# A change to a kernel

A Trainium2 kernel in raw Bass. Each change is traced through the code before it is run; then its result is given, and at the end why.

## The inputs

From the reference program:

~~~python
D_MODEL = 1024
BATCH = 1
SEQ = 512
DEPTH = 2
N_MIXERS = 2
N_RET_LAYERS = (DEPTH + 1) // 2
N_CONV_LAYERS = DEPTH // 2
RET_HEADS = 4
RET_DK = 256
RET_DV = 512
RET_QK = RET_HEADS * RET_DK
RET_V = RET_HEADS * RET_DV
RET_IN = 2 * RET_QK + 2 * RET_V
RET_CHUNK = 128
ROPE_BASE = 10000.0
CONV_WIDTH = 31
MOE_GROUPS = 4
MOE_EXPERTS_PER_GROUP = 8
MOE_EXPERTS = MOE_GROUPS * MOE_EXPERTS_PER_GROUP
MOE_TOPK = 2
MOE_FF = 512
MOE_BLOCK = 128
NORM_EPS = 1e-6
kernel_name = "hybrid_retention_conformer_hmoe"
_drawn_inputs = setup_inputs
def setup_inputs(seed: int = 0) -> dict:
    key = jax.random.key(seed)
    ks = iter(jax.random.split(key, 32))
    D = D_MODEL
    f32 = jnp.float32
    def nrm(shape, scale):
        return jax.random.normal(next(ks), shape, f32) * scale
    x = jax.random.normal(next(ks), (BATCH, SEQ, D), f32)
    offs = jax.random.randint(next(ks), (BATCH, 1), 0, 1024, dtype=jnp.int32)
    positions = (jnp.arange(SEQ, dtype=jnp.int32)[None, :] + offs).astype(jnp.int32)
    return {
        "x": x,
        "positions": positions,
        "norm_mix_g": 1.0 + nrm((DEPTH, D), 0.01),
        "norm_ffn_g": 1.0 + nrm((DEPTH, D), 0.01),
        "ret_w_in": nrm((N_RET_LAYERS, D, RET_IN), D ** -0.5),
        "ret_head_g": 1.0 + nrm((N_RET_LAYERS, RET_V), 0.01),
        "ret_w_out": nrm((N_RET_LAYERS, RET_V, D), RET_V ** -0.5),
        "conv_w_pw1": nrm((N_CONV_LAYERS, D, 2 * D), D ** -0.5),
        "conv_b_pw1": nrm((N_CONV_LAYERS, 2 * D), 0.01),
        "conv_w_dw": nrm((N_CONV_LAYERS, CONV_WIDTH, D), CONV_WIDTH ** -0.5),
        "conv_b_dw": nrm((N_CONV_LAYERS, D), 0.01),
        "conv_ln_g": 1.0 + nrm((N_CONV_LAYERS, D), 0.01),
        "conv_ln_b": nrm((N_CONV_LAYERS, D), 0.01),
        "conv_w_pw2": nrm((N_CONV_LAYERS, D, D), D ** -0.5),
        "conv_b_pw2": nrm((N_CONV_LAYERS, D), 0.01),
        "moe_w_rg": nrm((DEPTH, D, MOE_GROUPS), D ** -0.5),
        "moe_b_rg": nrm((DEPTH, MOE_GROUPS), 0.01),
        "moe_w_re": nrm((DEPTH, D, MOE_EXPERTS), D ** -0.5),
        "moe_b_re": nrm((DEPTH, MOE_EXPERTS), 0.01),
        "moe_w_gate": nrm((DEPTH, MOE_EXPERTS, D, MOE_FF), D ** -0.5),
        "moe_w_up": nrm((DEPTH, MOE_EXPERTS, D, MOE_FF), D ** -0.5),
        "moe_w_down": nrm((DEPTH, MOE_EXPERTS, MOE_FF, D), MOE_FF ** -0.5),
        "final_norm_g": 1.0 + nrm((D,), 0.01),
    }
def setup_inputs(seed=0):
    import zlib
    import numpy as np
    out = dict(_drawn_inputs(seed))
    spreads = {}
    factors = {'ret_head_g': 12.794,
     'conv_b_pw1': 3.908,
     'conv_b_dw': 3.539,
     'conv_ln_g': 33.315,
     'conv_ln_b': 32.31,
     'conv_b_pw2': 21.432,
     'moe_b_rg': 15.118,
     'final_norm_g': 32.057,
     'norm_ffn_g': 5.572,
     'moe_b_re': 4.593}
    for name, (base, spread) in spreads.items():
        noise = np.random.default_rng([zlib.crc32(name.encode()), seed]).standard_normal(out[name].shape)
        drawn = base * np.exp(spread * noise) if base else spread * noise
        out[name] = jnp.asarray(drawn.astype(out[name].dtype))
    for name, factor in factors.items():
        out[name] = (out[name] * factor).astype(out[name].dtype)
    return out
~~~

## The kernel

This version passes the check below. Parts that the changes do not touch are left out, as marked.

~~~python
from contextlib import ExitStack
import numpy as np
import concourse.bass as bass
from concourse import mybir
ALU = mybir.AluOpType
ACT = mybir.ActivationFunctionType
F32 = mybir.dt.float32
F32R = mybir.dt.float32r
I32 = mybir.dt.int32
U32 = mybir.dt.uint32
AX = mybir.AxisListType.X
P = 128
S = 512
D = 1024
NT = S // P
KT = D // P
HEADS, DK, DV = 4, 256, 512
# ... lines 18 to 21 left out
NE = NG * NPG
FF = 512
NL = 2
EPS = 1e-6
BLK = 32
QW = D // 4
GRP = 8
NBLK = 72
BIG = 1.0e6
# ... lines 31 to 36 left out
C_INV, C_QOFF, C_REV4, C_REV32, C_A = 584, 585, 586, 590, 622
C_EYE, NCONST = 630, 662
G_MIX, G_FFN, G_HEAD, B_PW1, B_DW, LN_G, LN_B, W_DW = 0, 16, 32, 48, 64, 72, 80, 88
# ... lines 40 to 49 left out
class Link:
    def __init__(self, eng, sem):
        self.eng, self.sem, self.n = eng, sem, 0
    def sent(self, ins):
        ins.then_inc(self.sem, 1)
        self.n = self.n + 1
    def wait(self):
        self.eng.wait_ge(self.sem, self.n)
    def done(self, ins):
# ... lines 59 to 65 stand in the diff
        def sem(name):
            return ctx.enter_context(nc.semaphore(name))
        def sems(name, n):
            return [sem(f"{name}{i}") for i in range(n)]
        def next_tensor():
            return -(-nc.sbuf_base // 32) * 32
        ps = ctx.enter_context(nc.psum_tensor("ps", [P, 8, 512], F32))
# ... lines 73 to 76 left out
        hT = sb("hT", [P, KT, S])
        area_a_at = next_tensor()
        area_a = sb("area_a", [P, 4096])
        area_b_at = next_tensor()
        area_b = sb("area_b", [P, KT * (S + PAD)])
        area_c_at = next_tensor()
        area_c = sb("area_c", [P, 6144])
        trig_at = next_tensor()
        trig = sb("trig", [P, 2, S])
        const = sb("const", [P, NCONST])
        par = sb("par", [P, NPAR])
        wr = sb("wr", [P, NL, KT, NG + NE])
        bias_2 = sb("bias_2", [P, D])
        bias_r = sb("bias_r", [P, NL, NG + NE])
# ... lines 91 to 99 stand in the diff
        hg = sb("hg", [P, QW])
        hgT = sb("hgT", [P, KT, BLK])
        sg_e = sb("sg_e", [P, P])
        a_e = sb("a_e", [P, P])
        aT_e = sb("aT_e", [P, P])
        def over(name, shape, under, words):
            return nc.alloc_sbuf_tensor_at(name, shape, F32R, offset=under + 4 * words)
# ... lines 107 to 109 left out
        hT_lo = over("hT_lo", [P, KT, S], ring_at, 5 * SLOT)
        oT_hi = over("oT_hi", [P, NT, S], area_a_at, 2048)
        oT_lo = over("oT_lo", [P, NT, S], area_c_at, 2048)
# ... lines 113 to 119 stand in the diff
        ss = small[:, 4:8]
        rt = small[:, 8:12]
        rstd = small[:, 12:16]
        group_exp = small[:, 48:64]
        expert_exp = small[:, 16:20]
# ... lines 125 to 139 left out
        z = area_c[:, 0:4096].rearrange("p (c s) -> p c s", c=KT)
        sig = area_c[:, 4096:5120].rearrange("p (b s) -> p b s", b=2)
        ln_root, ln_scale = sig[:, 0, :], sig[:, 1, :]
# ... lines 143 to 158 stand in the diff
        ranki, blki = room[:, 1816:1824].bitcast(I32), room[:, 1824:1832].bitcast(I32)
# ... lines 160 to 168 stand in the diff
        decay_loaded = sem("decay_loaded")
        par_loaded = sem("par_loaded")
# ... lines 171 to 177 stand in the diff
        root_ready = sem("root_ready")
# ... lines 179 to 185 left out
        combined = sem("combined")
# ... lines 187 to 201 left out
        def both(name):
            return sems(name, NL)
        wts_ready, rstd_ready, logitT_ready, logitT_mm, logit_mm, exp_arg, exp_ready, onehot_ready, rank_mm, cum_ready, spread_ready, idx_mm, idx_ready = (
# ... lines 205 to 217 stand in the diff
            return after_ret[s] + l * (16 * experts + in_conv[s])
# ... lines 219 to 229 left out
        def _(sp):
# ... lines 231 to 233 left out
            sp.dma_start(const[:, :], const_in).then_inc(const_loaded, 16)
# ... lines 235 to 264 left out
            for l in range(NL):
# ... lines 266 to 268 left out
                if l == 0:
                    load_slot(6, w_gu0[l, 2])
                    load_slot(7, w_gu1[l, 2])
# ... lines 272 to 279 stand in the diff
                        s_gu0, s_gu1, s_down = slots_of[n]
                        upto = sp.value_load(cum[0:1, bass.ds(DEPTH * turn + (n - 2), 1)], min_val=1, max_val=NBLK - 1)
# ... lines 282 to 284 left out
                        sp.wait_ge(gu_mm[l], upto)
                        load_slot(s_gu1, gu1_l[bass.ds(e * P, P), :])
                        sp.wait_ge(y_mm[l], upto)
                        load_slot(s_down, down_l[bass.ds(e * P, P), :])
                for e in range(LOOPED, NE):
# ... lines 290 to 293 left out
                    sp.wait_ge(gu_mm[l], upto)
                    load_slot(s_gu1, w_gu1[l, e])
                    sp.wait_ge(y_mm[l], upto)
                    load_slot(s_down, w_down[l, e])
                if l == 0:
                    total = sp.value_load(cum[0:1, NE:NE + 1], min_val=NE, max_val=NBLK - 1)
                    last = sp.value_load(cum[0:1, NE - 1:NE], min_val=1, max_val=NBLK - 1)
                    for j in range(4):
                        if j == 2:
                            sp.wait_ge(y_mm[l], last)
# ... lines 304 to 313 stand in the diff
                        load_slot(n, w_pw2[n])
# ... lines 315 to 334 left out
        def _(pool):
            def split_lo(n, place, s, at):
                pool.wait_ge(hi_ready, n + 1)
                nc.gpsimd.tensor_tensor(w_lo[:, place, :], ring[:, s, at:at + 512],
                                        w_hi[:, place, :].bitcast(F32), ALU.subtract).then_inc(lo_ready, 1)
            with pool.Fori(0, HEADS) as h:
# ... lines 341 to 353 stand in the diff
                            pool.wait_ge(z_ready, 2)
                            nc.gpsimd.tensor_tensor(z_sum, z[:, 0, :], z[:, 1, :], ALU.add).then_inc(z_summed, 1)
                            for c in (2, 3):
                                pool.wait_ge(z_ready, c + 1)
                                pool.wait_ge(z_summed, c - 1)
# ... lines 359 to 389 stand in the diff
            def norm_roots(n, x_ready):
                for i in range(NT):
                    x_ready(i)
                    link.done(nc.scalar.activation(xn[:, i, :], x[:, i, :], ACT.Square, accum_out=ss[:, i:i + 1]))
                    nc.scalar.activation(rt[:, i:i + 1], ss[:, i:i + 1], ACT.Sqrt, bias=eps,
                                         scale=1.0 / D).then_inc(root_ready, 1)
            def split_hi(n, place, s, at):
                act.wait_ge(tile_used, n + 1)
                nc.scalar.copy(w_hi[:, place, :], ring[:, s, at:at + 512]).then_inc(hi_ready, 1)
            def norm_hi(n, m, gain):
                for k in range(KT):
                    act.wait_ge(hT_mm, KT * n + k + 1)
                    nc.scalar.activation(hT_hi[:, k, :], ps[:, k, :], ACT.Copy,
                                         scale=par[:, gain + k:gain + k + 1]).then_inc(hThi_ready, 1)
            def turned_x(n):
                for k in range(0, KT, 2):
                    act.wait_ge(hT_mm, KT * n + k + 1)
                    nc.scalar.copy(hT[:, k, :], ps[:, k, :]).then_inc(hT_even, 1)
# ... lines 408 to 412 left out
            def expert_blocks(l):
                act.wait_ge(exp_arg[l], 1)
                nc.scalar.activation(group_exp, group_exp, ACT.Exp).then_inc(exp_ready[l], 1)
                act.wait_ge(exp_arg[l], 2)
# ... lines 417 to 434 stand in the diff
            for h in range(HEADS):
# ... lines 436 to 441 left out
                if h == 0:
# ... lines 443 to 447 left out
                    link.wait()
                    nc.scalar.activation(x_rt, x_ss, ACT.Sqrt, bias=eps, scale=1.0 / D).then_inc(x_root_ready, 1)
# ... lines 450 to 528 left out
        def _(pe):
# ... lines 530 to 549 left out
            def product(number, bank, weights_stand, operand=None, begin=True, last=True, tiles=range(TILES),
                        split=None, turned=None, done=None):
                tokens = operand or (hT_hi, hT_lo)
                for k in tiles:
# ... lines 554 to 562 left out
                    for m in range(4):
                        cols = slice(m * P, (m + 1) * P)
                        start, stop = begin and k == tiles[0], last and k == tiles[-1]
                        if weights_stand:
                            ins = three(ps[:, bank + m, :], [t[:, cols] for t in w], [t[:, row, :] for t in tokens],
                                        start, stop)
                        else:
                            ins = three(ps[:, bank + m, :], [t[:, row, cols] for t in tokens], w, start, stop)
                        if done is not None and k == tiles[-1] and m < 3:
                            ins.then_inc(done, 1)
                    ins.then_inc(tile_used, 1)
            def pick_rows(l, t):
                pe.wait_ge(rows_known[l], t + 1)
                if not (isinstance(t, int) and t == 0):
# ... lines 577 to 583 stand in the diff
            def turn_block(l, t):
                pe.wait_ge(staged[l], t + 1)
                for c in range(2):
                    last = nc.tensor.transpose(ps[:, 1, c * P:(c + 1) * P], hg[:, c * P:(c + 1) * P], ident)
                last.then_inc(t1_mm[l], 1)
            def route(l):
# ... lines 590 to 607 left out
                for i in range(NT):
# ... lines 609 to 620 stand in the diff
                pe.wait_ge(hgT_ready[l], t + 1)
                for n, (s, done) in enumerate(((s_gu0, gu_half), (s_gu1, gu_mm))):
                    pe.wait_ge(slot_loaded[s], 16 * turn + (expert_base(l, s) + 16))
                    for k in range(KT // 2):
                        for g in range(4):
                            last = nc.tensor.matmul(ps[32 * g:32 * g + 32, 2, 0:256], hgT[:, n * (KT // 2) + k, :],
                                                    gate_up[n][:, k, :, g * P:(g + 1) * P],
# ... lines 628 to 634 stand in the diff
                pe.wait_ge(aT_ready[l], t + 1)
# ... lines 636 to 645 stand in the diff
                        slots = slots_of[n]
                        first = pe.value_load(cum[0:1, bass.ds(DEPTH * turn + n, 1)], min_val=0, max_val=NBLK - 2)
                        after = pe.value_load(cum[0:1, bass.ds(DEPTH * turn + (n + 1), 1)], min_val=1, max_val=NBLK - 1)
                        with pe.Fori(first, after) as t:
                            one_block(l, t, turn, *slots)
                for e in range(LOOPED, NE):
                    first = pe.value_load(cum[0:1, e:e + 1], min_val=0, max_val=NBLK - 2)
# ... lines 653 to 658 stand in the diff
                pe.wait_ge(x_loaded[i], 16)
# ... lines 660 to 700 left out
                                turned=(4 * h if n == 0 else None))
# ... lines 702 to 707 stand in the diff
                    pe.wait_ge(u_ready, 2 * j - 2)
# ... lines 709 to 711 left out
            for m in range(ROUNDS):
                pe.wait_ge(u_ready, (6, 8)[m])
                for n in range(WIDTH - HELD[m]):
                    if n == 0 or n == DIAGS:
                        pe.wait_ge(diag_ready, KT if n == 0 else KT + 4)
                    for c in range(4):
                        for r in range(4):
                            rows, cols = square(r, c)
# ... lines 720 to 723 left out
                for c in range(4):
                    for r in range(4):
                        rows, cols = square(r, c)
                        last = nc.tensor.matmul(ps[cols, 4 * m + r, :], const[rows, C_EYE:C_EYE + BLK],
                                                held[m][rows, c, :], start=False, stop=True,
                                                tile_position=(32 * r, 32 * c))
# ... lines 730 to 748 left out
        def _(dve):
# ... lines 750 to 774 left out
            def first_max(l, scores, best, rev, n, oh, ready=None):
# ... lines 776 to 779 left out
                ins = V.tensor_tensor(oh, eq[:, :, 0:n], pick[:, :].unsqueeze(2).to_broadcast(shape), ALU.is_equal)
# ... lines 781 to 784 left out
            def know_rows(l, t):
                first = isinstance(t, int) and t == 0
                if not first:
                    dve.wait_ge(rows_known[l], t)
                    dve.wait_ge(pick_mm[l], t)
                dve.wait_ge(hot_step[l], 2 * t + 1)
                V.tensor_tensor(both_hot[:, :, :], const[:, C_MOD:C_MOD + BLK].unsqueeze(1).to_broadcast([P, 8, BLK]),
                                pos[:, :].unsqueeze(2).to_broadcast([P, 8, BLK]), ALU.is_equal) \
                    .then_inc(hot_step[l], 1)
                dve.wait_ge(hot_step[l], 2 * t + 2)
                V.tensor_tensor(block_rows[:, :, :], both_hot[:, 0:NT, :], both_hot[:, NT:2 * NT, :], ALU.add) \
                    .then_inc(rows_known[l], 1)
                V.tensor_scalar(pos[:, :], pos[:, :], -float(BLK), None, ALU.add).then_inc(hot_step[l], 1)
            def turned_block(l, t, gain):
                dve.wait_ge(t1_mm[l], t + 1)
                for c in range(2):
                    ins = V.tensor_tensor(
                        hgT[:, :, :].rearrange("p (q c) s -> p c q s", c=2)[:, c],
                        ps[:, 1, c * P:(c + 1) * P].rearrange("p (q s) -> p q s", q=4),
                        par[:, gain:gain + KT].rearrange("p (q c) -> p c q", c=2)[:, c].unsqueeze(2)
                        .to_broadcast([P, 4, BLK]), ALU.mult)
                ins.then_inc(hgT_ready[l], 1)
            def stage(l, t):
# ... lines 808 to 814 stand in the diff
                dve.wait_ge(logit_mm[l], 1)
# ... lines 816 to 820 left out
                link.wait()
# ... lines 822 to 833 left out
                link.wait()
# ... lines 835 to 840 left out
                link.done(V.scalar_tensor_tensor(out=le[:, :, :], in0=oh[:, 0:NT, :], scalar=-3.0 * FAR,
                                                 in1=le[:, :, :], op0=ALU.mult, op1=ALU.add))
# ... lines 843 to 848 stand in the diff
                link.done(V.tensor_scalar(blocks[:, :], count[:, :], 1.0, None, ALU.max))
                link.done(V.tensor_tensor_scan(upto[:, :], blocks[:, :], blocks[:, :], 0.0, ALU.add, ALU.bypass))
# ... lines 851 to 860 left out
                V.scalar_tensor_tensor(out=pos[:, :], in0=base[:, :], scalar=float(BLK), in1=rank[:, :],
                                       op0=ALU.mult, op1=ALU.add).then_inc(hot_step[l], 1)
                know_rows(l, 0)
                link.done(V.tensor_copy(ranki[:, :], rank[:, :]))
                link.done(V.tensor_single_scalar(blki[:, :], ranki[:, :], 5, ALU.arith_shift_right))
# ... lines 866 to 918 stand in the diff
            V.memset(small[:, 0:4], EPS).then_inc(pad_zero, 1)
            link.done(V.memset(cum[:, 0:1], 0))
            dve.wait_ge(par_loaded, 16)
            norm_lo(0, 0, G_MIX)
            V.sem_inc(x_added, 8)
# ... lines 924 to 948 left out
            with dve.Fori(0, HEADS // 2) as pair:
                for odd in range(2):
# ... lines 951 to 969 left out
                    for i in range(NT):
# ... lines 971 to 974 left out
                        V.scalar_tensor_tensor(out=sg[:, i, :], in0=ps[:, B + i, :], scalar=rstd[:, i:i + 1],
                                               in1=sg[:, i, :], op0=ALU.mult, op1=ALU.mult).then_inc(on_ready, 1)
# ... lines 977 to 982 left out
                    for m in range(8):
# ... lines 984 to 986 left out
                        V.tensor_tensor(x[:, i, n * 512:(n + 1) * 512], x[:, i, n * 512:(n + 1) * 512], ps[:, (A if n else B) + i, :],
                                        ALU.add).then_inc(x_added, 1)
            dve.wait_ge(x_added, 8 * HEADS + 8)
# ... lines 990 to 997 stand in the diff
            link.sent(V.memset(uT[:, :, 0:PAD], 0.0))
            for n, lot in ((0, range(KT)), (DIAGS, range(4, KT))):
                for c in lot:
# ... lines 1001 to 1003 left out
                    V.tensor_tensor(dst, const[:, C_EYE:C_EYE + BLK].unsqueeze(1).to_broadcast([P, many, BLK]),
                                    par[:, at:at + many].unsqueeze(2).to_broadcast([P, many, BLK]),
                                    ALU.mult).then_inc(diag_ready, 1)
            link.wait()
            def glu(j):
                for c in (2 * j, 2 * j + 1):
                    dve.wait_ge(sig_ready, c + 1)
                    V.scalar_tensor_tensor(out=uT[:, c, PAD:PAD + S], in0=ps[:, 4 * (j % 2) + c % 2, :],
                                           scalar=par[:, B_PW1 + c:B_PW1 + c + 1], in1=sig[:, c % 2, :],
                                           op0=ALU.add, op1=ALU.mult).then_inc(u_ready, 1)
            glu(0)
            taps = steps = 0
            for m in range(ROUNDS):
                for pair in range(2):
# ... lines 1018 to 1020 left out
                    for k in range(HELD[m]):
                        for c in (2 * pair, 2 * pair + 1):
                            steps = steps + 1
# ... lines 1024 to 1054 left out
            def scale_z(k):
                V.tensor_tensor(z[:, k, :], z[:, k, :], ln_scale, ALU.mult).then_inc(zn_ready, 1)
# ... lines 1057 to 1064 left out
            for n in range(2):
                for i in range(NT):
# ... lines 1067 to 1070 left out
                    V.tensor_tensor(x[:, i, n * 512:(n + 1) * 512], x[:, i, n * 512:(n + 1) * 512],
                                    ps[:, 4 * n + i, :], ALU.add).then_inc(x2_added, 1)
# ... lines 1073 to 1083 stand in the diff
    c[:, C_ID:C_ID + P] = np.eye(P)
    c[:, C_TRI:C_TRI + P] = p[:, None] < p[None, :]
# ... lines 1086 to 1090 left out
    c[:, C_EYE:C_EYE + BLK] = p[:, None] % BLK == np.arange(BLK)[None, :]
    c[:, C_REV4:C_REV4 + NG] = NG - np.arange(NG)
# ... lines 1093 to 1099 stand in the diff
        decay[h] = np.where(gap >= 0, (1.0 - 2.0 ** (-5.0 - h)) ** np.maximum(gap, 0), 0.0) * DK ** -0.5
    return c, decay.astype(np.float32)
def kernel(**inputs):
# ... lines 1103 to 1105 left out
    const, decay = shape_constants()
# ... lines 1107 to 1115 left out
    def slots(w):
        n = w.shape[1]
        return w.reshape(KT, P, n, 512).transpose(2, 1, 0, 3).reshape(n, P, SLOT)
    def tiled(w):
        rows, cols = w.shape[2:]
# ... lines 1121 to 1124 left out
    arrays = {
# ... lines 1126 to 1129 left out
        "w_out": a["ret_w_out"][0].reshape(HEADS, 4, P, D).transpose(0, 2, 1, 3).reshape(HEADS, P, SLOT),
        "w_pw1": slots(a["conv_w_pw1"][0].reshape(D, 2, 4, 2 * P).transpose(0, 2, 1, 3).reshape(D, 4, 4 * P)),
# ... lines 1132 to 1138 stand in the diff
    aps = [nc.dram_tensor(n, arrays[n].shape, mybir.dt.from_np(arrays[n].dtype), kind="ExternalInput").ap()
# ... lines 1140 to 1144 left out
~~~

## The check

Each version is built for the chip and then run in the instruction-level simulator with its race detector on. The run must end, and the outputs must be finite and agree with the reference within bounds. A version can fail by a data race, a semaphore race, a deadlock, NaN or inf, wrong values, a read of memory that it has not written, or a refusal by the build. The simulator fills memory that was never written with NaN and refuses most reads of bytes that still belong to an earlier tile.

## Change 1, to the kernel above

~~~diff
--- before.py
+++ after.py
@@ -59,7 +59,7 @@
         self.sent(ins)
         self.wait()
 def program(nc, x_in, pos_in, const_in, decay_in, par_in, w_qk, w_v, w_g, w_out, w_pw1, w_pw2, b_pw2,
-            w_router, b_router, w_gu0, w_gu1, w_down, g_final, out):
+            w_router, b_router, w_gu0, w_gu1, w_down, g_final, tok_in, out):
     with ExitStack() as ctx:
         def sb(name, shape, dt=F32):
             return ctx.enter_context(nc.sbuf_tensor(name, shape, dt))
@@ -91,9 +91,11 @@
         small = sb("small", [P, 64])
         counting = sb("counting", [P, 2, P], F32R)
         cum = sb("cum", [P, NE + 2], I32)
-        idx = sb("idx", [P, NBLK], I32)
-        idx_s = sb("idx_s", [P, GRP], I32)
-        wts = sb("wts", [P, 2, NT])
+        slots = sb("slots", [P, 2 * NBLK])
+        slot_now = sb("slot_now", [P, 1])
+        coef = sb("coef", [P, 3, 8])
+        wts_hi = sb("wts_hi", [P, 8], F32R)
+        wts = sb("wts", [P, 8])
         pos = sb("pos", [P, 2 * NT])
         both_hot = sb("both_hot", [P, 2 * NT, BLK])
         block_rows = sb("block_rows", [P, NT, BLK])
@@ -113,7 +115,10 @@
         route_at = 4096
         onehot_r = over("onehot_r", [P, (NT * 2 + 1) * NE], area_c_at, route_at + 1152)
         slot_hot_r = over("slot_hot_r", [P, 8, P], trig_at, 0)
-        block_hot_r = over("block_hot_r", [P, 8, NBLK], area_c_at, route_at)
+        block_hot_r = over("block_hot_r", [P, 3, 8, NBLK], area_c_at, route_at)
+        y_hi = over("y_hi", [P, QW], area_c_at, route_at)
+        y_lo = over("y_lo", [P, QW], area_c_at, route_at + QW)
+        slot_tok = over("slot_tok", [P, S], area_c_at, route_at + 2 * QW)
         ident = const[:, C_ID:C_ID + P]
         ones = const[:, C_ONE:C_ONE + P]
         eps = small[:, 0:1]
@@ -143,16 +148,13 @@
         z_sum = area_c[:, 5120:5632]
         held = [z[:, 4:8, :], ring[:, 2, 0:2048].rearrange("p (c s) -> p c s", c=4)]
         z_squares = area_a[:, :].rearrange("p (c s) -> p c s", c=KT)
-        ytile = [area_a[:, 0:2048], area_a[:, 2048:4096],
-                 hT[:, 0:4, :].rearrange("p k s -> p (k s)"), hT[:, 4:8, :].rearrange("p k s -> p (k s)")]
-        room = area_c[:, route_at:route_at + GRP * QW]
+        room = area_c[:, route_at:route_at + 2048]
         logitsT = area_c[0:NG + NE, route_at:route_at + S]
         logits = room[:, 512:656].rearrange("p (i e) -> p i e", i=NT)
         le = room[:, 656:784].rearrange("p (i e) -> p i e", i=NT)
         eq = room[:, 784:912].rearrange("p (i e) -> p i e", i=NT)
-        block_hot = room[:, 576:1152].rearrange("p (j b) -> p j b", j=8)
-        work = room[:, 1440:1696].rearrange("p (j e) -> p j e", j=8)
-        table = room[:, 1696:1696 + NBLK]
+        block_hot = room[:, 1152:1728].rearrange("p (j b) -> p j b", j=8)
+        work = room[:, 0:256].rearrange("p (j e) -> p j e", j=8)
         group_hot = room[:, 1768:1784].rearrange("p (i g) -> p i g", i=NT)
         pick, best, second, gate = (room[:, 1784 + 4 * n:1788 + 4 * n] for n in range(4))
         rank, base = room[:, 1800:1808], room[:, 1808:1816]
@@ -160,9 +162,8 @@
         count, blocks, upto = room[:, 1832:1864].bitcast(I32), room[:, 1864:1896], room[:, 1896:1928]
         places = [ring[:, n, :] for n in range(NSLOT)] + \
             [area_c[:, 0:SLOT], area_b[:, 0:SLOT], hT[:, :, :].rearrange("p k s -> p (k s)")]
-        gfin = trig[:, :, :].rearrange("p a s -> p (a s)")
-        y_out = area_c[:, 4096:4096 + GRP * QW].rearrange("p (b c) -> p b c", b=GRP)
-        y_dram = [nc.dram_tensor(f"y_dram{l}", [8 * S, QW], F32, kind="Internal").ap() for l in range(NL)]
+        gfin = bias_2[:, :]
+        tok_number = trig[:, 0, :]
         slot_loaded = sems("slot_loaded", 3 * DEPTH)
         x_loaded = sems("x_loaded", NT)
         const_loaded = sem("const_loaded")
@@ -171,7 +172,6 @@
         router_loaded = sem("router_loaded")
         pos_loaded = sem("pos_loaded")
         gfin_loaded = sem("gfin_loaded")
-        y_loaded = [sems(f"y_loaded{l}_", NT) for l in range(NL)]
         out_stored = sem("out_stored")
         dve_link = sem("dve_link")
         act_link = sem("act_link")
@@ -205,13 +205,11 @@
             both(n) for n in ("wts_ready", "rstd_ready", "logitT_ready", "logitT_mm", "logit_mm", "exp_arg", "exp_ready", "onehot_ready", "rank_mm", "cum_ready",
                               "spread_ready", "idx_mm", "idx_ready"))
         hot_step, rows_known, pick_mm, staged = (both(n) for n in ("hot_step", "rows_known", "pick_mm", "staged"))
-        scattered_lo, scattered_hi, y_free, rows_out = (
-            both(n) for n in ("scattered_lo", "scattered_hi", "y_free", "rows_out"))
+        tok_loaded, slot_known, tok_hot, y_split, y_rounded, first_mm, second_mm, added = (
+            both(n) for n in ("tok_loaded", "slot_known", "tok_hot", "y_split", "y_rounded", "first_mm", "second_mm", "added"))
         gu_half = both("gu_half")
-        idx_copied, t1_mm, hgT_ready, gu_mm, silu_ready, act_ready, t2_mm, aT_ready, \
-            y_mm, y_ready = (
-                both(n) for n in ("idx_copied", "t1_mm", "hgT_ready", "gu_mm",
-                                  "silu_ready", "act_ready", "t2_mm", "aT_ready", "y_mm", "y_ready"))
+        t1_mm, hgT_ready, gu_mm, silu_ready, act_ready, t2_mm, aT_ready, y_mm = (
+            both(n) for n in ("t1_mm", "hgT_ready", "gu_mm", "silu_ready", "act_ready", "t2_mm", "aT_ready", "y_mm"))
         after_ret = [64, 64, 64, 64, 0, 0, 0, 0, 0]
         def expert_base(l, s):
             experts = len(range(s // 3, NE, DEPTH))
@@ -272,8 +270,9 @@
                 sp.wait_ge(logitT_mm[l], 1)
                 load_slot(8, w_down[l, 2])
                 sp.wait_ge(cum_ready[l], 1)
+                sp.wait_ge(idx_mm[l], 1)
+                sp.dma_start(tok_number, tok_in.partition_broadcast(P)).then_inc(tok_loaded[l], 16)
                 if l == 1:
-                    sp.wait_ge(idx_mm[l], 1)
                     sp.dma_start(gfin, g_final.partition_broadcast(P)).then_inc(gfin_loaded, 16)
                 with sp.Fori(1, LOOPED // DEPTH) as turn:
                     for n in range(DEPTH):
@@ -304,10 +303,6 @@
                         else:
                             sp.wait_ge(gu_mm[l], last if j < 2 else total)
                         load_slot(j, w_pw1[j])
-                sp.wait_ge(rows_out[l], 1)
-                for i in range(NT):
-                    sp.dma_start(ytile[i], y_dram[l].rearrange("(t r) c -> t (r c)", r=8)[i * P:(i + 1) * P, :]) \
-                        .then_inc(y_loaded[l][i], 16)
                 if l == 0:
                     for n in range(2):
                         sp.wait_ge(lo_ready, ret_tiles + (n + 1) * TILES)
@@ -341,13 +336,7 @@
                 for s in range(4):
                     for k in range(TILES):
                         split_lo(4 * TILES * h + (s * TILES + k), k % NWT, s, tile_column(s == 3, k))
-            scatter_bound = pool.to_reg(8 * S - 1)
             for l in range(NL):
-                def scatter(b):
-                    pool.indirect_dma_start(
-                        y_dram[l], bass.IndirectOffsetOnAxis(ap=idx_s[:, b:b + 1].bitcast(U32), axis=0),
-                        y_out[:, b, :], None, bounds_check=scatter_bound, oob_is_err=False) \
-                        .then_inc((scattered_lo if b < GRP // 2 else scattered_hi)[l], 16)
                 if l == 1:
                     for n in range(pw1_tiles + 2 * TILES):
                         if n == pw1_tiles + NWT:
@@ -359,31 +348,17 @@
                                 nc.gpsimd.tensor_tensor(z_sum, z_sum, z[:, c, :], ALU.add).then_inc(z_summed, 1)
                         split_lo(ret_tiles + n, n % NWT, n // TILES % 4, tile_column(False, n % TILES))
                 pool.wait_ge(idx_ready[l], 1)
-                pool.sem_inc(y_free[l], GRP)
-                total = pool.value_load(cum[0:1, NE:NE + 1], min_val=NE, max_val=NBLK - GRP)
-                steps = pool.value_load(cum[0:1, NE + 1:NE + 2], min_val=NE // GRP - 1, max_val=NBLK // GRP - 2)
-                with pool.Fori(0, steps) as g:
-                    pool.tensor_copy(idx_s[:, :], idx[:, bass.ds(GRP * g, GRP)]).then_inc(idx_copied[l], 1)
-                    pool.wait_ge(idx_copied[l], g + 1)
-                    for b in range(GRP):
-                        pool.wait_ge(y_ready[l], GRP * g + (b + 1))
-                        pool.nop(nofuse=True)
-                        scatter(b)
-                        if b == GRP - 2:
-                            pool.wait_ge(scattered_lo[l], 8 * GRP * g + 8 * GRP)
-                            pool.sem_inc(y_free[l], GRP // 2)
-                    pool.wait_ge(scattered_hi[l], 8 * GRP * g + 8 * GRP)
-                    pool.sem_inc(y_free[l], GRP // 2)
-                pool.tensor_copy(idx_s[:, :], idx[:, bass.ds(GRP * steps, GRP)]).then_inc(idx_copied[l], 1)
-                pool.wait_ge(idx_copied[l], steps + 1)
-                for b in range(GRP):
-                    pool.wait_ge(y_ready[l], GRP * steps + (b + 1))
+                pool.wait_ge(tok_loaded[l], 16)
+                total = pool.value_load(cum[0:1, NE:NE + 1], min_val=NE, max_val=NBLK - 1)
+                with pool.Fori(0, total) as t:
+                    pool.wait_ge(tok_hot[l], t + 1)
                     pool.nop(nofuse=True)
-                    scatter(b)
-                pool.wait_ge(scattered_lo[l], 8 * GRP * steps + 8 * GRP)
-                pool.wait_ge(scattered_hi[l], 8 * GRP * steps + 8 * GRP)
-                pool.wait_ge(pick_mm[l], total + 2)
-                pool.sem_inc(rows_out[l], 1)
+                    pool.tensor_copy(slot_now[:, :], slots[:, bass.ds(t, 1)]).then_inc(slot_known[l], 1)
+                    pool.wait_ge(slot_known[l], t + 1)
+                    pool.wait_ge(second_mm[l], t + 1)
+                    pool.nop(nofuse=True)
+                    nc.gpsimd.tensor_scalar(slot_tok[:, :], tok_number, slot_now[:, 0:1], None,
+                                            ALU.is_equal).then_inc(tok_hot[l], 1)
         @block.scalar
         def _(act):
             link = Link(act, act_link)
@@ -417,18 +392,16 @@
                 nc.scalar.activation(expert_exp, expert_exp, ACT.Exp).then_inc(exp_ready[l], 1)
                 act.wait_ge(cum_ready[l], 1)
                 total = act.value_load(cum[0:1, NE:NE + 1], min_val=NE, max_val=NBLK - 1)
-                act.wait_ge(wts_ready[l], 1)
+                act.wait_ge(idx_ready[l], 1)
                 with act.Fori(0, total) as t:
                     act.wait_ge(gu_mm[l], t + 1)
                     nc.scalar.activation(sg_e[:, :], ps[:, 2, 0:P], ACT.Silu).then_inc(silu_ready[l], 1)
                     act.wait_ge(t2_mm[l], t + 1)
                     nc.scalar.copy(aT_e[:, :], ps[:, 3, 0:P]).then_inc(aT_ready[l], 1)
                     act.wait_ge(y_mm[l], t + 1)
-                    act.wait_ge(y_free[l], t + 1)
-                    nc.scalar.copy(area_c[:, bass.ds((t % GRP) * QW + 4096, QW)], ps[:, 4, 0:QW]) \
-                        .then_inc(y_ready[l], 1)
-                act.wait_ge(y_ready[l], total)
-                act.sem_inc(y_ready[l], GRP)
+                    act.wait_ge(second_mm[l], t + 1)
+                    nc.scalar.activation(y_hi[:, :], ps[:, 3, P:P + QW], ACT.Copy,
+                                         scale=slots[:, bass.ds(t + NBLK, 1)]).then_inc(y_rounded[l], 1)
             act.dma_start(par[:, :], par_in).then_inc(par_loaded, 16)
             act.wait_ge(par_loaded, 16)
             norm_hi(0, 0, G_MIX)
@@ -577,7 +550,7 @@
                     pe.wait_ge(staged[l], t)
                 for i in range(NT):
                     for g in range(4):
-                        last = nc.tensor.matmul(ps[32 * g:32 * g + 32, 6, 0:QW], block_rows[:, i, :],
+                        last = nc.tensor.matmul(ps[32 * g:32 * g + 32, 0, 0:QW], block_rows[:, i, :],
                                                 xn[:, i, g * QW:(g + 1) * QW],
                                                 start=(i == 0), stop=(i == NT - 1), tile_position=(0, 32 * g))
                 last.then_inc(pick_mm[l], 1)
@@ -609,12 +582,21 @@
                     pe.wait_ge(xn_ready, 4 * (2 * l) + i + 1)
                 pick_rows(l, 0)
                 turn_block(l, 0)
-                pick_rows(l, 1)
                 pe.wait_ge(spread_ready[l], 1)
                 for j in range(8):
-                    last = nc.tensor.matmul(ps[:, 7, 0:NBLK], slot_hot_r[:, j, :], block_hot_r[:, j, :],
-                                            start=(j == 0), stop=(j == 7))
+                    last = nc.tensor.matmul(ps[:, 7, 0:3 * NBLK].rearrange("p (q b) -> p q b", q=3), slot_hot_r[:, j, :],
+                                            block_hot_r[:, :, j, :], start=(j == 0), stop=(j == 7))
                 last.then_inc(idx_mm[l], 1)
+            def put_rows(half, bank, done):
+                for i in range(2):
+                    cols = slice((2 * half + i) * P, (2 * half + i + 1) * P)
+                    for n, part in enumerate((y_hi, y_lo)):
+                        for g in range(4):
+                            rows = slice(32 * g, 32 * g + 32)
+                            last = nc.tensor.matmul(ps[:, bank + g, i * QW:(i + 1) * QW], slot_tok[rows, cols],
+                                                    part[rows, :], start=(i == 0 and n == 0), stop=(i == 1 and n == 1),
+                                                    tile_position=(32 * g, 0))
+                last.then_inc(done, 1)
             def one_block(l, t, turn, s_gu0, s_gu1, s_down):
                 gate_up = [places[s].rearrange("p (k w f) -> p k w f", k=KT // 2, w=2) for s in (s_gu0, s_gu1)]
                 down = places[s_down].rearrange("p (k d) -> p k d", k=4)
@@ -628,7 +610,11 @@
                                                     start=(n == 0 and k == 0), stop=(n == 1 and k == KT // 2 - 1),
                                                     tile_position=(0, 32 * g))
                     last.then_inc(done[l], 1)
-                pick_rows(l, t + 2)
+                pe.wait_ge(y_split[l], t + 1)
+                pe.wait_ge(tok_hot[l], t + 1)
+                pe.wait_ge(added[l], 4 * t + 4)
+                put_rows(0, 4, first_mm[l])
+                pick_rows(l, t + 1)
                 pe.wait_ge(act_ready[l], t + 1)
                 nc.tensor.transpose(ps[:, 3, 0:P], a_e[:, :], ident).then_inc(t2_mm[l], 1)
                 turn_block(l, t + 1)
@@ -636,10 +622,12 @@
                 pe.wait_ge(slot_loaded[s_down], 16 * turn + (expert_base(l, s_down) + 16))
                 for k in range(4):
                     for g in range(4):
-                        last = nc.tensor.matmul(ps[32 * g:32 * g + 32, 4, 0:256], aT_e[:, k * BLK:(k + 1) * BLK],
+                        last = nc.tensor.matmul(ps[32 * g:32 * g + 32, 3, P:P + QW], aT_e[:, k * BLK:(k + 1) * BLK],
                                                 down[:, k, g * 256:(g + 1) * 256],
                                                 start=(k == 0), stop=(k == 3), tile_position=(0, 32 * g))
                 last.then_inc(y_mm[l], 1)
+                pe.wait_ge(added[l], 4 * t + 6)
+                put_rows(1, 4, second_mm[l])
             def experts(l):
                 with pe.Fori(0, LOOPED // DEPTH) as turn:
                     for n in range(DEPTH):
@@ -653,6 +641,12 @@
                     after = pe.value_load(cum[0:1, e + 1:e + 2], min_val=1, max_val=NBLK - 1)
                     with pe.Fori(first, after) as t:
                         one_block(l, t, e // DEPTH, *slots_of[e % DEPTH])
+                total = pe.value_load(cum[0:1, NE:NE + 1], min_val=NE, max_val=NBLK - 1)
+                pe.wait_ge(y_split[l], total + 1)
+                pe.wait_ge(tok_hot[l], total + 1)
+                pe.wait_ge(added[l], 4 * total + 4)
+                put_rows(0, 4, first_mm[l])
+                put_rows(1, 0, second_mm[l])
             pe.sem_inc(tile_used, NWT)
             pe.wait_ge(const_loaded, 16)
             for i in range(NT):
@@ -702,6 +696,7 @@
             turn_x(x_added, 8 * HEADS + 8)
             route(0)
             experts(0)
+            pe.wait_ge(combined, NT)
             turn_norm(2)
             for j in range(4):
                 if j >= 2:
@@ -808,7 +803,7 @@
                 if not (isinstance(t, int) and t == 0):
                     dve.wait_ge(t1_mm[l], t)
                 dve.wait_ge(pick_mm[l], t + 1)
-                V.tensor_copy(hg[:, :], ps[:, 6, 0:QW]).then_inc(staged[l], 1)
+                V.tensor_copy(hg[:, :], ps[:, 0, 0:QW]).then_inc(staged[l], 1)
             def route(l, gain):
                 dve.wait_ge(logitT_mm[l], 1)
                 V.tensor_copy(logitsT, ps[0:NG + NE, 0, :]).then_inc(logitT_ready[l], 1)
@@ -843,6 +838,17 @@
                 link.done(V.tensor_reduce(second[:, :], le[:, :, :], AX, ALU.max))
                 V.tensor_tensor(expert_exp, second[:, :], best[:, :], ALU.subtract).then_inc(exp_arg[l], 1)
                 first_max(l, le[:, :, :], second[:, :], rev, NE, oh_r[:, NT:2 * NT, :], onehot_ready[l])
+                dve.wait_ge(exp_ready[l], 2)
+                link.done(V.tensor_reduce(gate[:, :], group_exp.rearrange("p (i g) -> p i g", i=NT), AX, ALU.add))
+                link.done(V.reciprocal(gate[:, :], gate[:, :]))
+                link.done(V.tensor_scalar(second[:, :], expert_exp, 1.0, None, ALU.add))
+                link.done(V.reciprocal(second[:, :], second[:, :]))
+                link.done(V.tensor_tensor(wts[:, 0:NT], second[:, :], gate[:, :], ALU.mult))
+                link.done(V.tensor_tensor(wts[:, NT:2 * NT], wts[:, 0:NT], expert_exp, ALU.mult))
+                link.done(V.tensor_copy(wts_hi[:, :], wts[:, :]))
+                link.sent(V.tensor_copy(coef[:, 1, :], wts_hi[:, :].bitcast(F32)))
+                link.sent(V.tensor_tensor(coef[:, 2, :], wts[:, :], wts_hi[:, :].bitcast(F32), ALU.subtract))
+                link.done(V.tensor_copy(coef[:, 0, :], const[:, C_A:C_A + 8]))
                 dve.wait_ge(rank_mm[l], 1)
                 link.done(V.tensor_scalar(count[:, :], ps[:, 5, 8 * NE:9 * NE], BLK - 1.0, None, ALU.add))
                 link.done(V.tensor_single_scalar(count[:, :], count[:, :], 5, ALU.arith_shift_right))
@@ -866,53 +872,61 @@
                 link.done(V.tensor_single_scalar(ranki[:, :], ranki[:, :], BLK - 1, ALU.bitwise_and))
                 link.done(V.tensor_copy(rank[:, :], ranki[:, :]))
                 link.done(V.tensor_tensor(base[:, :], base[:, :], blki[:, :], ALU.add))
-                link.sent(V.tensor_tensor(block_hot[:, :, :],
+                link.done(V.tensor_tensor(block_hot[:, :, :],
                                           const[:, C_IOTA:C_IOTA + NBLK].unsqueeze(1).to_broadcast([P, 8, NBLK]),
                                           base[:, :].unsqueeze(2).to_broadcast([P, 8, NBLK]), ALU.is_equal))
-                stage(l, 0)
-                know_rows(l, 1)
-                turned_block(l, 0, gain)
                 link.sent(V.tensor_tensor(slot_hot_r[:, :, :],
                                           const[:, C_MOD:C_MOD + P].unsqueeze(1).to_broadcast([P, 8, P]),
                                           rank[:, :].unsqueeze(2).to_broadcast([P, 8, P]), ALU.is_equal))
-                link.wait()
-                V.tensor_tensor(block_hot_r[:, :, :], block_hot[:, :, :],
-                                const[:, C_A:C_A + 8].unsqueeze(2).to_broadcast([P, 8, NBLK]), ALU.mult) \
+                stage(l, 0)
+                link.sent(V.tensor_tensor(block_hot_r[:, 0], block_hot[:, :, :],
+                                          coef[:, 0, :].unsqueeze(2).to_broadcast([P, 8, NBLK]), ALU.mult))
+                turned_block(l, 0, gain)
+                link.done(V.tensor_tensor(block_hot_r[:, 1], block_hot[:, :, :],
+                                          coef[:, 1, :].unsqueeze(2).to_broadcast([P, 8, NBLK]), ALU.mult))
+                V.tensor_tensor(block_hot_r[:, 2], block_hot[:, :, :],
+                                coef[:, 2, :].unsqueeze(2).to_broadcast([P, 8, NBLK]), ALU.mult) \
                     .then_inc(spread_ready[l], 1)
-                stage(l, 1)
-                know_rows(l, 2)
+                know_rows(l, 1)
                 dve.wait_ge(idx_mm[l], 1)
-                link.done(V.tensor_scalar(table, ps[:, 7, 0:NBLK], 0.0, BIG, ALU.is_equal, ALU.mult))
-                link.done(V.tensor_tensor(table, table, ps[:, 7, 0:NBLK], ALU.add))
-                V.tensor_scalar(idx[:, :], table, 4.0, const[:, C_QOFF:C_QOFF + 1],
-                                ALU.mult, ALU.add).then_inc(idx_ready[l], 1)
-                dve.wait_ge(exp_ready[l], 2)
-                link.done(V.tensor_reduce(gate[:, :], group_exp.rearrange("p (i g) -> p i g", i=NT), AX, ALU.add))
-                link.done(V.reciprocal(gate[:, :], gate[:, :]))
-                link.done(V.tensor_scalar(second[:, :], expert_exp, 1.0, None, ALU.add))
-                link.done(V.reciprocal(second[:, :], second[:, :]))
-                link.done(V.tensor_tensor(wts[:, 0, :], second[:, :], gate[:, :], ALU.mult))
-                V.tensor_tensor(wts[:, 1, :], wts[:, 0, :], expert_exp, ALU.mult).then_inc(wts_ready[l], 1)
-            def expert_blocks(l, gain):
+                link.done(V.tensor_copy(slots[:, NBLK:2 * NBLK], ps[:, 7, 2 * NBLK:3 * NBLK]))
+                link.sent(V.tensor_tensor(slots[:, NBLK:2 * NBLK], slots[:, NBLK:2 * NBLK], ps[:, 7, NBLK:2 * NBLK],
+                                          ALU.add))
+                link.done(V.tensor_copy(slots[:, 0:NBLK], ps[:, 7, 0:NBLK]))
+                V.sem_inc(idx_ready[l], 1)
+                link.sent(V.tensor_scalar(y_hi[:, :], const[:, 0:QW], 0.0, None, ALU.mult))
+                link.sent(V.tensor_scalar(y_lo[:, :], const[:, 0:QW], 0.0, None, ALU.mult))
+                link.done(V.tensor_scalar(slot_tok[:, :], const[:, 0:S], 0.0, None, ALU.mult))
+                V.sem_inc(y_split[l], 1)
+                V.sem_inc(tok_hot[l], 1)
+                V.sem_inc(added[l], 4)
+            def add_tile(i, bank):
+                return V.tensor_tensor(x[:, i, :].rearrange("p (g c) -> p g c", g=4),
+                                       x[:, i, :].rearrange("p (g c) -> p g c", g=4),
+                                       ps[:, bank:bank + 4, i % 2 * QW:(i % 2 + 1) * QW], ALU.add)
+            def expert_blocks(l, gain, n):
                 total = dve.value_load(cum[0:1, NE:NE + 1], min_val=NE, max_val=NBLK - 1)
                 with dve.Fori(0, total) as t:
                     dve.wait_ge(silu_ready[l], t + 1)
                     V.tensor_tensor(a_e[:, :], sg_e[:, :], ps[:, 2, P:2 * P], ALU.mult).then_inc(act_ready[l], 1)
-                    dve.wait_ge(gu_mm[l], t + 1)
+                    dve.wait_ge(first_mm[l], t + 1)
+                    add_tile(0, 4).then_inc(added[l], 1)
+                    stage(l, t + 1)
+                    add_tile(1, 4).then_inc(added[l], 1)
                     turned_block(l, t + 1, gain)
-                    stage(l, t + 2)
-                    know_rows(l, t + 3)
-            def combine(l, n):
-                dve.wait_ge(wts_ready[l], 1)
-                for i in range(NT):
-                    dve.wait_ge(y_loaded[l][i], 16)
-                    for k in range(2):
-                        ins = V.scalar_tensor_tensor(out=x[:, i, :], in0=ytile[i][:, k * D:(k + 1) * D],
-                                                     scalar=wts[:, k, i:i + 1], in1=x[:, i, :],
-                                                     op0=ALU.mult, op1=ALU.add)
-                        if k == 0:
-                            link.done(ins)
-                    ins.then_inc(combined, 1)
+                    know_rows(l, t + 2)
+                    dve.wait_ge(y_rounded[l], t + 1)
+                    V.scalar_tensor_tensor(out=y_lo[:, :], in0=ps[:, 3, P:P + QW],
+                                           scalar=slots[:, bass.ds(t + NBLK, 1)], in1=y_hi[:, :].bitcast(F32),
+                                           op0=ALU.mult, op1=ALU.subtract).then_inc(y_split[l], 1)
+                    dve.wait_ge(second_mm[l], t + 1)
+                    add_tile(2, 4).then_inc(added[l], 1)
+                    add_tile(3, 4).then_inc(added[l], 1)
+                for i in range(NT):
+                    if i % 2 == 0:
+                        dve.wait_ge(second_mm[l] if i else first_mm[l], total + 1)
+                    dve.wait_ge(added[l], 4 * total + (i + 1))
+                    add_tile(i, 0 if i > 1 else 4).then_inc(combined, 1)
                     if i > 0:
                         scale_norm(n, [i - 1])
                 scale_norm(n, [NT - 1])
@@ -990,8 +1004,7 @@
             turned_x(1)
             expert_norm(0, 1)
             route(0, G_FFN)
-            expert_blocks(0, G_FFN)
-            combine(0, 2)
+            expert_blocks(0, G_FFN, 2)
             norm_lo(2, 1, G_MIX + KT)
             for i in range(NT):
                 link.sent(V.tensor_tensor(x[:, i, :], x[:, i, :], bias_2[:, :], ALU.add))
@@ -1073,11 +1086,10 @@
             turned_x(3)
             expert_norm(1, 3)
             route(1, G_FFN + KT)
-            expert_blocks(1, G_FFN + KT)
             dve.wait_ge(gfin_loaded, 16)
-            combine(1, 4)
+            expert_blocks(1, G_FFN + KT, 4)
 _NAMES = ("x_in", "pos_in", "const_in", "decay_in", "par_in", "w_qk", "w_v", "w_g", "w_out", "w_pw1", "w_pw2", "b_pw2",
-          "w_router", "b_router", "w_gu0", "w_gu1", "w_down", "g_final")
+          "w_router", "b_router", "w_gu0", "w_gu1", "w_down", "g_final", "tok_in")
 def shape_constants():
     c = np.zeros((P, NCONST), np.float32)
     p = np.arange(P)
@@ -1093,7 +1105,7 @@
     c[:, C_REV32:C_REV32 + NE] = NE - np.arange(NE)
     for j in range(8):
         tok = (j % NT) * P + p
-        c[:, C_A + j] = 2 * tok + j // NT + 1
+        c[:, C_A + j] = tok + 1
     gap = np.arange(S)[None, :] - p[:, None]
     decay = np.zeros((HEADS, P, S), np.float64)
     for h in range(HEADS):
@@ -1132,7 +1144,7 @@
         "w_pw2": slots(crossed(a["conv_w_pw2"][0]).reshape(D, 2, 512)), "b_pw2": a["conv_b_pw2"], "w_router": router.transpose(2, 0, 1, 3),
         "b_router": np.concatenate([a["moe_b_rg"], a["moe_b_re"]], axis=1).reshape(1, NL * (NG + NE)),
         "w_gu0": gate_up[:, :, :, 0], "w_gu1": gate_up[:, :, :, 1], "w_down": tiled(a["moe_w_down"]),
-        "g_final": a["final_norm_g"].reshape(1, D),
+        "g_final": a["final_norm_g"].reshape(1, D), "tok_in": np.arange(1, S + 1, dtype=np.float32).reshape(1, S),
     }
     arrays = {k: np.ascontiguousarray(v) for k, v in arrays.items()}
     nc = bacc.Bacc("TRN2", target_bir_lowering=False, num_devices=1)
~~~

### Trace

1. Hunks in order.
   - Parameter `tok_in` is added.
   - SBUF: `idx`, `idx_s` and the old `wts` give way to `slots` [P,144], `slot_now`, `coef`, `wts_hi`, `wts` [P,8].
   - Overlays: `block_hot_r` becomes [P,3,8,72] at area_c word 4096; `y_hi`, `y_lo`, `slot_tok` are laid at 4096, 4352, 4608.
   - `room` is relaid (`block_hot` at 1152, `work` at 0). `gfin` moves to `bias_2`; `tok_number` is `trig[:, 0, :]`. `ytile`, `y_out`, `y_dram` go.
   - Semaphores: scatter ones leave; `tok_loaded, slot_known, tok_hot, y_split, y_rounded, first_mm, second_mm, added` arrive.
   - SP: token load after `idx_mm`; row loads removed.
   - Pool: scatter loop replaced by a token one-hot loop.
   - ACT: `y_hi` = scaled bank 3.
   - PE: `pick_rows` to bank 0, index matmul 216 columns in bank 7, `put_rows` into banks 4-7 (and 0-3 at the end), y into bank 3 columns 128-383, tail after the loops, `combined` wait.
   - DVE: weights earlier, three planes, zero start, `add_tile`, combine merged.
   - Host: `C_A` is token+1; `tok_in` is 1..512.

2. Does `room` overlap itself badly? `block_hot_r` is 3*8*72 = 1728 words, room 0..1728. `block_hot` is room 1152..1728, exactly plane 2. Planes 0 and 1 land on 0..1152, clear of it. Plane 2 is written in place by `V.tensor_tensor(block_hot_r[:, 2], block_hot...` with the same element order, after `link.done` on plane 1 has drained the earlier readers. `onehot_r` (room 1152..1440) is overwritten by `block_hot`, after `dve.wait_ge(rank_mm[l], 1)`; the DVE uses of it that form `base` precede that write. `work` at 0..256 sits on dead `logitsT`, since `logit_mm` was waited. `rank`, `base` and the rest start at 1784, untouched.

3. Are the slot tables right? Column j holds choice j//4, tile j%4. `wts[:, 0:NT]` and `wts[:, NT:2*NT]` use that order, and so does `C_A`. `slot_hot_r` compares `C_MOD` with rank mod 32, so all four 32-partition groups carry the same slots. Plane 0 gives token+1, or 0 for an empty slot; `tok_in` starts at 1, so an empty slot matches nothing. Planes 1 and 2 add to the weight. The output pattern is 3*72 = 216 columns, under 512. The values hold.

4. Who fills `y_hi`, `y_lo`, `slot_tok` before block 0's `put_rows`? DVE multiplies finite `const` columns (662 wide, 512 used) by 0 after `idx_mm`, so PE is done with `block_hot_r`. `link.done` waits for all three before `V.sem_inc(y_split[l], 1)`, `tok_hot` 1, `added` 4. No unwritten bytes are read.

5. PSUM accumulation in `put_rows`: bank+g gets `start` only at i=0, n=0. That clears the bank's bits; i=1's columns 256-511 are then overwritten by n=0 and accumulated by n=1. This is the single-first-flag idiom that the Trainium skill's PSUM page allows for disjoint columns. The row tiles g use separate banks, so the warning about row tiles in one bank is respected.

6. Run t=0. PE: gate/up; waits y_split 1, tok_hot 1, added 4, all met; `put_rows(0,4)` gives first_mm 1; `pick_rows(1)` needs rows_known 2 (`know_rows(l, 1)`) and staged 1; then act_ready 1. DVE: silu, `a_e`, first_mm 1, tile 0 add (added 5), `stage(1)` on pick_mm 2, tile 1 add (added 6). PE: `turn_block(1)` on staged 2, down product, y_mm 1, waits added 4*0+6 = 6, second half, second_mm 1. ACT: y_mm 1 and second_mm 1, rounds `y_hi`, y_rounded 1. DVE: turned block, `know_rows(2)`, y_rounded 1, `y_lo` gives y_split 2, then second_mm 1 and tiles 2, 3 (added 8). Pool: second_mm 1, tok_hot 2. No cycle appears.

7. Block t=1 waits y_split 2, tok_hot 2, added 8: all supplied above. A middle block t waits y_split t+1, added 4t+4, then 4t+6; the supplies are 1+t, 4+4t and 4+4t+2. At the end, PE waits total+1, total+1 and 4*total+4, which the last trip gives. DVE's final waits, `4*total + (i+1)`, are at most 4*total+4.

8. Bank 3 sharing: is the transpose of block t+1 written while y of block t is read? PE passes y_split t+2 first, and that DVE read follows y_rounded, so both readers are finished. The down product follows `aT_ready`, so ACT's read of columns 0-127 is over. Bank 0: `pick_rows(t+1)` waits staged t+1, covering stage(t). The logits copy out of bank 0 precedes rows_known 1. The last `put_rows(1, 0)` takes banks 0-3: DVE's reads of 0 and 1 stand ahead of the y_split it waited for, and the VectorE queue is strict FIFO; bank 2's readers ended at act_ready.

9. Removed waits. DVE's `gu_mm` wait guarded `hgT`; now `first_mm` t+1 and `t1_mm` t+2 come after gate/up on PE, where matmuls complete in order. ACT's next `y_hi` write waits second_mm. Pool's `pick_mm` wait guarded `xn`; combined now follows first_mm total+1, issued after the last `pick_rows`. `pe.wait_ge(combined, NT)` keeps `turn_norm(2)` off banks still being added.

10. Same-engine x updates: add_tile(0) at t+1 reads what t wrote. It follows first_mm t+2, before which PE required added 4t+8, so completion is established through PE. Tiles 2 and 3 follow through second_mm.

11. DMA overlays: `tok_number` overwrites `slot_hot_r` only after `idx_mm`; Pool waits `tok_loaded` 16. Layer 1's `slot_hot_r` write follows all layer 0 blocks. `gfin` on `bias_2` loads after `idx_mm[1]`, past the add of `bias_2`. `gfin_loaded` before `expert_blocks(1)` depends only on SP's earlier lines, so it blocks nothing. `tok_hot` has two incrementers, but Pool's first follows its wait for DVE's.

12. Operands: GpSimd touches only SBUF; each DVE op has one PSUM tensor. The register-held scalar operands `slots[:, bass.ds(t + NBLK, 1)]` on ACT and DVE come with this change; the Trainium skill describes [P,1] scalars but does not say how a builder treats a moving one. The fp32r row tile of 32 by 128 uses all columns, so the forced column group agrees. `slots` inside `experts` is a local name and shadows nothing used there. SBUF grows by about 400 bytes; the total cannot be formed.

13. No fault was found. The riskiest access is `y_hi` and `slot_tok` rewritten under PE's reads, closed by `second_mm[l], t + 1` on ACT and Pool. The residual doubt is the build accepting the moving scalars, and left-out lines. The forecast is a pass.

Verdict before the run: it passes the check (chance of passing: 77 in 100).

### Result

The version passed the check.

## Why change 1 passed

A near version failed with a data race:

~~~text
RaceCondition: Single-core race (core 0)
WRITE(slot_now) without proper synchronization with prior op READ(slot_now) which is Pool instruction #139, but this WRITE is only synchronized with Pool instructions through #137.
Prior Instruction I-599 :  PL TensorScalarPtr out=[dt.float32r@slot_tok_60_set:[[512, 128], [1, 512]]] in=[dt.float32@trig_set:[[1024, 128], [1, 512]], dt.float32@slot_now_set:[[1, 128], [1, 1]]] op0=AluOpType.is_equal reverse0=False op1=AluOpType.bypass reverse1=False apply_transpose=False is_tensor_scalar_addr=False is_scalar_tensor_tensor=False is_tensor_tensor_scan=False negate_second_output=False  update:S[tok_hot0]++1
[cut]
~~~

From that version to this one:

~~~diff
--- before.py
+++ after.py
@@ -352,4 +352,6 @@
                 total = pool.value_load(cum[0:1, NE:NE + 1], min_val=NE, max_val=NBLK - 1)
                 with pool.Fori(0, total) as t:
+                    pool.wait_ge(tok_hot[l], t + 1)
+                    pool.nop(nofuse=True)
                     pool.tensor_copy(slot_now[:, :], slots[:, bass.ds(t, 1)]).then_inc(slot_known[l], 1)
                     pool.wait_ge(slot_known[l], t + 1)
~~~

The place where it could most easily break is `slot_now`, one [P,1] tile reused on every Pool trip. `pool.tensor_copy(slot_now[:, :], ...)` overwrites the value that the previous trip's `tensor_scalar` reads as its scalar.

In the near version no wait stood between them. The `slot_known` wait orders only copy before read. `second_mm` at t+1 comes after the copy, and the previous trip's wait covered only `second_mm` t. The message names exactly this pair: a WRITE of `slot_now` against the READ by the `TensorScalarPtr` that writes `slot_tok` and updates `tok_hot0`. That read is Pool #139, while the write is synchronized only through #137.

The added `pool.wait_ge(tok_hot[l], t + 1)` closes it. DVE's `V.sem_inc(tok_hot[l], 1)` supplies 1 and each earlier trip's `tensor_scalar` adds 1, so t+1 is reached only when the previous trip's read has completed. At t = 0 DVE's increment alone meets it; at t = 1 the first `tensor_scalar` is needed too.

The rule, that queue order on Pool does not count as synchronization between two instructions like these, comes from the message. Both operands start at partition 0, so the same core handles the same partitions; whether the near version would misbehave on a chip is not run, nor does this pass settle the chip.

The trace in hindsight. The pass was reached without testing the `slot_now` overwrite. Step 11 came nearest: "Pool's first follows its wait for DVE's" uses the added wait, but for `tok_hot`'s two incrementers only. Step 13 names `y_hi` and `slot_tok` as riskiest, closed by `second_mm`; that line comes too late for `slot_now`.

Step 2 is false in "`rank`, `base` and the rest start at 1784": `group_hot` starts at 1768 and `rank` at 1800. Both lie above 1728, so its conclusion stands. The counts of steps 6, 7 and 10 recount correctly.

Step 2 on `base` and step 3 on `C_MOD` rest on left-out lines. The pass settles step 12's doubt for the builder: it accepts the moving scalars.

To carry over. When a loop reuses a one-column scalar tile on Pool, check that the overwrite waits on the completion of the previous trip's reader, and that this wait stands before the write.
